# A change to a kernel

A Trainium2 kernel in raw Bass. Each change is traced through the code before it is run; then its result is given, and at the end why.

## The inputs

From the reference program:

~~~python
D_MODEL = 2048
BATCH = 1
SEQ = 256
DEPTH = 2
CHUNK = 64
MIX_A = D_MODEL
MIX_B = D_MODEL
MIX = MIX_A + MIX_B
H_A = 8
DV_A = MIX_A // H_A
DK_A = DV_A // 2
QK_A = H_A * DK_A
H_B = 8
DB = MIX_B // H_B
CONV_W = 4
LRU_C = 8.0
EPS = 1e-6
SEG_SIZES = [2 * QK_A, MIX_A, MIX_A, MIX_A, H_A, H_A, MIX_B, MIX_B]
SPLIT_AT = [int(s) for s in np.cumsum(SEG_SIZES)[:-1]]
N_IN = int(sum(SEG_SIZES))
DEPTH_2 = 4
N_MIXERS = 3
HEAD_DIM = 128
MIX_WIDTH = (3 * D_MODEL) // 4
MIX_HEADS = MIX_WIDTH // HEAD_DIM
MEM_WIDTH = D_MODEL // 4
MEM_HEADS = MEM_WIDTH // HEAD_DIM
BRANCH_WIDTH = MIX_WIDTH + MEM_WIDTH
N_MEM = 256
GMLP_GROUP = 128
Q_BLOCK = 128
DIFF_HEAD_DIM = HEAD_DIM // 2
REL_BUCKETS = 32
REL_MAX_DIST = 128
NEG = -1e30
A_IN = 2 * MIX_WIDTH + MEM_WIDTH + BRANCH_WIDTH
B_IN = 3 * MIX_WIDTH + MIX_HEADS + MEM_WIDTH + BRANCH_WIDTH
C_IN = 3 * MIX_WIDTH + MEM_WIDTH + BRANCH_WIDTH
N_A = (DEPTH_2 + 2) // 3
N_B = (DEPTH_2 + 1) // 3
N_C = DEPTH_2 // 3
def setup_inputs(seed=0):
    out = dict(first_inputs(seed))
    for name, value in second_inputs(seed + 1).items():
        if name != "x":
            out[name + "_2"] = value
    return out
def setup_inputs(seed=0):
    import zlib
    import numpy as np
    out = dict(_drawn_inputs(seed))
    spreads = {}
    factors = {'i_bias': 8.0,
     'head_norm_g': 4.263,
     'b_a': 8.0,
     'b_x': 8.0,
     'mem_norm_g_2': 8.0,
     'mem_q_norm_g_2': 8.0,
     'mem_k_norm_g_2': 8.0,
     'a_ln_g_2': 5.253,
     'a_ln_b_2': 8.0,
     'b_q_norm_g_2': 8.0,
     'b_k_norm_g_2': 8.0,
     'c_q_norm_g_2': 8.0,
     'c_k_norm_g_2': 7.994,
     'c_subln_g_2': 8.0}
    for name, (base, spread) in spreads.items():
        noise = np.random.default_rng([zlib.crc32(name.encode()), seed]).standard_normal(out[name].shape)
        drawn = base * np.exp(spread * noise) if base else spread * noise
        out[name] = __import__('jax').numpy.asarray(drawn.astype(out[name].dtype))
    for name, factor in factors.items():
        out[name] = (out[name] * factor).astype(out[name].dtype)
    return out
~~~

## The kernel

This version passes the check below. Parts that the changes do not touch are left out, as marked.

~~~python
from contextlib import ExitStack
import concourse.bass as bass
import numpy as np
from concourse import mybir
F32 = mybir.dt.float32
F32R = mybir.dt.float32r
ALU = mybir.AluOpType
ACT = mybir.ActivationFunctionType
AX = mybir.AxisListType
P = 128
D = 2048
S = 256
KT = D // P
CH = 512
NB = 8
KB = KT // NB
RING = 4
LEAD = 3
FIRST = 2
EPS = 1e-6
HA = 8
DV = 256
COL_QK, COL_V, COL_O, COL_ZA = 0, 2048, 4096, 6144
COL_G = 8192
COL_XB = 8208
COL_ZB = 10256
MIXW = 1536
MH = 12
NG, HG, QC, LB, LW, BA, BX, LM = 0, 16, 32, 96, 112, 176, 192, 208
NPAR = 224
NG2, MG, MQ, MK_, BQ, BK, CQ, CK, CS = 0, 64, 80, 84, 88, 89, 90, 91, 92
NPAR2 = 93
C_ID, C_TRI, C_CAUSAL, C_BLK, C_BMUL, C_ONE = 0, 128, 384, 768, 1152, 1280
N_CONST = C_ONE + 1
def bucket_onehot():
    oh = np.zeros((32, 384), np.float32)
    first = BUCKET_FIRST
    for r in range(383):
        rel = r - 255
        n = abs(rel)
        b = n if n < 8 else 8 + sum(n >= f for f in first)
        oh[(16 if rel > 0 else 0) + b, r] = 1.0
    return oh
BUCKET_FIRST = (12, 16, 23, 32, 46, 64, 91)
# ... lines 45 to 52 left out
    for base, m in ((C_CAUSAL, causal), (C_BLK, block)):
# ... lines 54 to 58 left out
    def __init__(self, kind, *, l=0, j=0, h=0, hh=0, m=0, p=0, i=0, a=0, r=0, w=0, grp=0,
                 src=None, dst=None, ready=None, kt0=0, gain=None, rs=None, sub=0, store=None, hn=None,
                 taps=0, bias=0, g=None, two=False, cols=0, weights=None, xt=None, chunk=None, mode=None,
                 bank=None, gives=None, at=None, pt=None, ms=None, to=None, form=None, par=0, emptied=None,
                 order=None):
        self.kind = kind
        self.l, self.j, self.h, self.hh, self.m, self.p = l, j, h, hh, m, p
        self.i, self.a, self.r, self.w, self.grp = i, a, r, w, grp
        self.src, self.ready, self.dst, self.kt0, self.gain, self.store = src, ready, dst, kt0, gain, store
        self.rs, self.sub, self.taps, self.bias, self.to = rs, sub, taps, bias, to
        self.two, self.cols, self.weights = two, cols, weights
        self.hn, self.g, self.xt, self.chunk, self.at, self.pt, self.ms = hn, g, xt, chunk, at, pt, ms
        self.mode, self.bank, self.gives = mode, bank, gives
        self.form, self.par, self.emptied, self.order = form, par, emptied, order
BANKS = {
# ... lines 74 to 78 left out
    "wst": {"tr": "ws_out"},
}
EMPTIED = {"hn": "hn_out", "vt": "vt_out", "cq": "cq_x", "cx": "cx_x", "mv": "mv_out", "to": "to_out",
           "gt": "gt_out", "zb": "zb_out", "ge": "ge_o", "ox": "ox_out"}
TIMES = {"ge_o": 2, "ge_x": 2, "ge_y": 2, "ge_t": 2}
class Plan:
    def __init__(self):
        self.slots = []
        self.at = {}
        self.chunks = 0
        self.blocks = 0
        self.emptier = [None, None]
    def here(self):
        return len(self.slots)
    def piece(self, slot, kind, **kw):
        p = Piece(kind, **kw)
        self.at.setdefault(slot, []).append(p)
        return p
    def empty(self, n):
        self.slots += [None] * n
    def chunk(self, weights, form, src, kind, need=None, order=None, **kw):
        par = self.chunks % 2
        c = Piece("chunk", weights=weights, form=form, src=src, par=par, emptied=self.emptier[par],
                  order=order or range(NB))
        self.chunks += 1
        for i in range(NB):
            self.slots.append((c, i, self.blocks, (need or {}).get(i)))
            self.blocks += 1
        c.done = self.blocks
        e = self.piece(self.here(), kind, chunk=c, **kw)
        self.emptier[par] = (EMPTIED[kind], e)
        return e
    def close(self):
        self.empty(max(self.at) + 1 - self.here())
        count, last, holder, used = {}, {}, {}, {}
        for s in range(self.here()):
            here = self.at.setdefault(s, [])
            here.sort(key=lambda p: p.kind not in EMPTIED)
            if self.slots[s]:
                used[self.slots[s][0].src] = self.slots[s][2] + 1
            for p in here:
                p.n = count.get(p.kind, 0)
                count[p.kind] = p.n + 1
                p.last = dict(last)
                p.used = dict(used)
                p.prev = {}
                banks = {p.bank: p.gives} if p.kind == "lg" else BANKS.get(p.kind, {})
                for bank, signal in banks.items():
                    p.prev[bank] = holder.get(bank)
                    holder[bank] = (signal, p)
                last[p.kind] = p
        return self
def make_plan():
    pl = Plan()
    def tp(slot, src, ready, dst, kt0, gain):
        return pl.piece(slot, "tp", src=src, ready=ready, dst=dst, kt0=kt0, gain=gain)
    def tiles(pieces, signal="tp_lo", where=(0, 2, 4, 6)):
        return {i: (signal, p) for i, p in zip(where, pieces)}
# ... lines 137 to 148 left out
    xt = []
    assert pl.here() == FIRST
    for i in range(4):
        hn = pl.chunk(("w_mem_kv_2", i, 0, 0), "tok", "y", "hn", need=tiles(mem_tp) if i == 0 else None,
                      rs="m", sub=4)
# ... lines 154 to 159 left out
    for l in range(2):
        base = pl.here()
# ... lines 162 to 174 left out
        ya, lr = [], []
# ... lines 176 to 199 left out
        def lru_gate(p):
            pl.chunk(("w_in", l, COL_ZB + CH * p, 0), "feat", "u", "zb")
            pl.piece(pl.here() + 4, "lrz", l=l, p=p)
            lr.append(pl.piece(pl.here() + 5, "lry", l=l, p=p))
# ... lines 204 to 212 left out
            lru_gate(p)
        h0 = pl.here()
        xt = []
        for j in range(4):
            ox = pl.chunk(("w_out", l, CH * j, D), "tok", "y", "ox", j=j, store=False,
                          need=tiles(lr, "yb_lo") if j == 0 else None)
            pl.piece(pl.here(), "sq", j=j, ready=("ox_out", ox))
            if l == 0:
                xt.append(tp(pl.here() + 1, "x%d" % j, ("ox_out", ox), "u", 4 * j, ("par", NPAR + NG + 4 * j, 1)))
    pl.piece(h0 + 12, "load_fg")
# ... lines 223 to 230 left out
    for i in range(4):
        kind = "ABCA"[i]
# ... lines 233 to 235 left out
        base = pl.here()
        pl.piece(base + 1, "load_kv", i=i)
        need = tiles(xt)
        def gate(grp):
            pl.chunk(w_in + (col_g + CH * grp, 0), "tok", "u", "gt")
        def queries(col, sub, gain, dst, need=None):
            hn = pl.chunk(w_in + (col, 0), "tok", "u", "hn", need=need, rs="x", sub=sub)
            pl.piece(pl.here() + 2, "qt", hn=hn, gain=gain, dst=dst, store=None)
        def attention(mode, grp, slot):
            late = mode == "C"
            for j in range(4):
                s = slot + 3 * j
                if late:
                    pl.piece(s - 2, "cb", h=4 * grp + j)
                at = [pl.piece(s + m, "lm" if mode == "mem" else "lg", mode=mode, j=j, h=4 * grp + j, m=m,
                               bank="nm" if m else "sc", i=i, gives="lg_l") for m in range(2 if late else 1)]
                for m, a in enumerate(at):
                    pl.piece(s + 1 + m, "ex", mode=mode, m=m, at=[a])
                pt = pl.piece(s + 2 + late, "pt", mode=mode, at=at)
                end = s + 3 + late
                pl.piece(end, "pv", mode=mode, j=j, at=at, pt=pt)
            if late:
                pl.piece(end, "fc")
            fi = pl.piece(end + 1 + late, "fi")
            return tp(end + 2 + late, "o", ("fi_out", fi), "y", 4 * grp, ("par2", CS, 0) if late else None)
        if kind == "A":
            pl.piece(base + 2, "wst", a=i // 3, r=0)
            pl.piece(base + 3, "wst", a=i // 3, r=1)
# ... lines 264 to 269 left out
                pl.piece(pl.here() + 2 + j, "ln", a=i // 3, j=j)
            queries(col_mq, 4, ("par2", MQ + i, "mem"), "qt")
            gate(3)
            tm = attention("mem", 3, pl.here() - NB + 3)
            ts = []
            for grp in range(3):
                pl.chunk(w_in + (CH * grp, 0), "tok", "u", "ge", to=("ug", grp))
                gate(grp)
                sv = pl.piece(pl.here() + 1, "sv", grp=grp)
                ts.append(tp(pl.here() + 3, "o", ("sv_out", sv), "y", 4 * grp, None))
        else:
            queries(col_mq, 4, ("par2", MQ + i, "mem"), "qt", need=need)
            pl.piece(base + 3, "rs", dst="x")
            gate(3)
            tm = attention("mem", 3, pl.here() - NB + 3)
            if kind == "B":
                pl.piece(base + 4, "rx")
                pl.piece(base + 20, "gates_w", cols=MH, weights=("b_w_in_2", 0, 3 * MIXW))
                g = pl.piece(base + 23, "gates_mm", xt=xt[3])
                pl.piece(base + 26, "gates_in", g=g, l=2, two=False)
                pl.piece(base + 28, "gates_row", g=g, two=False)
                pl.piece(base + 30, "gates_sum", two=False)
            ts = []
            sub, gq, gk = (4, BQ, BK) if kind == "B" else (8, CQ, CK)
            for grp in range(3):
# ... lines 295 to 300 left out
        need = tiles([ts[0], ts[1], tm, ts[2]])
        order = [0, 1, 2, 3, 6, 7, 4, 5]
        xt = []
        for j in range(4):
            ox = pl.chunk(("w_out_2", i, CH * j, 0), "tok", "y", "ox", j=j, store=i == 3,
                          need=need if j == 0 else None, order=order if j == 0 else None)
            if i < 3:
                pl.piece(pl.here(), "sq", j=j, ready=("ox_out", ox))
                xt.append(tp(pl.here() + 1, "x%d" % j, ("ox_out", ox), "u", 4 * j,
                             ("par2", NG2 + 16 * (i + 1) + 4 * j, 1)))
    return pl.close()
def log1p_poly(x, s, s2, acc, step, parts=(0, 1)):
    def run(v):
        if 0 in parts:
            step(v.tensor_scalar(s, x, 2.0, None, ALU.add))
            step(v.reciprocal(s, s))
            step(v.tensor_tensor(s, s, x, ALU.mult))
            step(v.tensor_tensor(s2, s, s, ALU.mult))
            step(v.tensor_scalar(acc, s2, 1.0 / 19, None, ALU.mult))
        if 1 not in parts:
            return
        for k in (17, 15, 13, 11, 9, 7, 5, 3):
            step(v.scalar_tensor_tensor(out=acc, in0=acc, scalar=1.0 / k, in1=s2, op0=ALU.add, op1=ALU.mult))
        step(v.scalar_tensor_tensor(out=acc, in0=acc, scalar=1.0, in1=s, op0=ALU.add, op1=ALU.mult))
        step(v.tensor_scalar(acc, acc, 2.0, None, ALU.mult))
    return run
def program(nc, A, out):
    pl = make_plan()
    V, SC_E, T, G = nc.vector, nc.scalar, nc.tensor, nc.gpsimd
    with ExitStack() as ctx:
        def sb(name, shape, dt=F32):
            return ctx.enter_context(nc.sbuf_tensor(name, shape, dt))
        def bank(name, n):
            return ctx.enter_context(nc.psum_tensor(name, [P, n, 512], F32))
        sems = {}
        def sem(name):
            if name not in sems:
                sems[name] = ctx.enter_context(nc.semaphore(name))
            return sems[name]
        RAW = sb("weights_raw", [P, RING, KB, CH])
        WH = sb("weights_hi", [P, RING, KB, CH], F32R)
        WL = sb("weights_lo", [P, RING, KB, CH], F32R)
        ACTS = {"u": (sb("u_hi", [P, KT, S], F32R), sb("u_lo", [P, KT, S], F32R)),
                "y": (sb("y_hi", [P, KT, S], F32R), sb("y_lo", [P, KT, S], F32R))}
        X = sb("x_rows", [P, 2, D])
        CST = sb("constants_sb", [P, N_CONST])
        PAR = sb("params_one", [P, 2 * NPAR])
        PAR2 = sb("params_two", [P, NPAR2])
        PARQ = sb("query_gains", [P, NPAR2])
        SM = sb("smalls", [P, 256])
        QKB = sb("qk_tiles", [P, 4096])
        W = sb("work", [P, 13824])
        ACC = bank("acc", 4)
        TR = bank("tr", 2)
        SCB = bank("sc", 1)
        NMB = bank("nm", 1)
        kvd = nc.dram_tensor("kv_scratch", [4, 2, P, 1024], F32).ap()
        tbd = nc.dram_tensor("bias_scratch", [MH, P, 384], F32).ap()
        def view(t, at, *dims):
            n = int(np.prod(dims))
            v = t[:, at:at + n]
            if len(dims) == 2:
                v = v.rearrange("p (a b) -> p a b", b=dims[1])
            if len(dims) == 3:
                v = v.rearrange("p (a b c) -> p a b c", b=dims[1], c=dims[2])
            return v
        ID = CST[:, C_ID:C_ID + P]
        ONE = CST[:, C_ONE:C_ONE + 1].to_broadcast([P, P])
        TZ = view(W, 0, 2, 512)
        SZ = view(W, 1024, 2, 512)
        O = view(W, 2048, 2, 512)
        JK = view(W, 3072, 512)
        VB4 = view(W, 3584, 2, 2, 257)
        TO = view(W, 4612, 2, 512)
        E = view(W, 5636, 384)
        PTM = view(W, 6020, 384)
        XP = view(W, 6404, 4, 259)
        CV = view(W, 7440, 4, 256)
        ZB = view(W, 8464, 4, 256)
        TRB = view(W, 9488, 4, 256)
        TIB = view(W, 10512, 4, 256)
        SQB = view(W, 11536, 4, 256)
        ZT = view(W, 12560, 4, 256)
        ROWS_L = view(W, 10512, 7, 256)
        WGR_L = view(W, 8464, KT, 16)
        QT = view(W, 3584, 4, 256)
        KTB = view(W, 4608, 4, 256)
        VB = view(W, 5632, 2, 512)
        WGR_B = view(W, 5632, KT, 16)
        WGH = ACTS["y"][0][:, 0:8].rearrange("p k (a b) -> p (k a) b", b=P)
        WGL = ACTS["y"][1][:, 0:8].rearrange("p k (a b) -> p (k a) b", b=P)
        SQ = view(W, 6656, 2, 512)
        NBUF = view(W, 7680, 2, 512)
        LBM = [view(W, 8704, 384), view(W, 12560, 384)]
        PB = [view(W, 9216, 512), view(W, 9728, 512)]
        PTB = view(W, 10240, 512)
        BT = [view(W, 10752, 256), view(W, 11008, 256)]
        BM = [view(W, 11264, 384), view(W, 11776, 384)]
        ROWS_B = view(W, 11776, 7, 256)
        TBV = view(W, 12560, 384)
        TBL = view(W, 12160, MH)
        OH = view(W, 12944, 384)
        LNG = view(W, 3584, MIXW)
        LNB = view(W, 5120, MIXW)
        UG = view(W, 4608, 2, 512)
        WS = view(W, 7680, MH, P)
        GX = view(W, 9728, 512)
        GT = view(W, 3072, 512)
        VG = view(W, 10752, 2, MIXW)
        WAX = view(QKB, 2048, 2, 4, 256)
        FG = view(QKB, 0, D)
        MK = view(QKB, 2048, 4, 256)
        MV = view(QKB, 3072, 2, 512)
        WT = view(QKB, 0, MH, P)
        BSR = view(QKB, 1536, P)
        BST = view(QKB, 1664, MH)
        DG = view(W, 5636, 2, P)
        DG_B = view(W, 9216, 2, P)
        RB = sb("rms_rows", [P, S])
        MGT = sb("mem_gains", [P, 16])
        MGR = view(W, 640, P)
        DECAY = sb("lru_decay", [P, 2, 16])
        at = [0]
        def small(n):
            at[0] += n
            return SM[:, at[0] - n:at[0]]
        SSQ = small(8)
        MS = small(2)
        RSTD = {"x": small(2), "m": small(2)}
        HALF = {"x": small(2), "m": small(2)}
        SS = small(16)
        PWH = small(16)
        TW = small(16)
        DEN = small(4)
        R4 = small(4)
        R2 = small(4)
        ST_FLAT = small(36)
        ST = ST_FLAT[:, 0:24].rearrange("p (a b) -> p a b", b=6)
        MVS = small(8).rearrange("p (a b) -> p a b", b=2)
        VV = small(4)
        PW4 = small(4)
        SC4 = small(4)
        GC = small(32)
        NMX = small(4)
        SMX = small(4)
        RR = small(4)
        NLAM = small(1)
        LAMS = small(2)
        MH_ = small(16)
        GB = small(6)
        def wait(eng, name, p):
            if isinstance(p, Piece):
                p = (p.n + 1) * TIMES.get(name, 1)
            if p:
                eng.wait_ge(sem(name), p)
        def ref(eng, r):
            if r is not None:
                wait(eng, r[0], r[1])
        block = ctx.enter_context(nc.Block())
        def gate_cols(w, raw, cols):
            if cols == MH:
                return w[:, :, 0:MH], raw[:, :, 0:MH]
            return (w[:, :, 0:64].rearrange("p k (g c) -> p k g c", c=32)[:, :, :, 0:HA],
                    raw.rearrange("p k (g c) -> p k g c", c=HA))
        def w_rows(weights, row0, rows, cols):
            name, l, col = weights
            return A[name][l][row0:row0 + rows, col:col + cols]
        def done(p):
            return p.chunk.done
        def param(gain, k):
            if gain[0] == "mg":
                return MGT[:, gain[1] + k:gain[1] + k + 1]
            if gain[0] == "par":
                return PAR[:, gain[1] + k:gain[1] + k + 1]
            c = gain[1] + (k if gain[2] == 1 else 0)
            return PAR2[:, c:c + 1]
        def acc(p):
            return ACC[:, 2 * p.chunk.par:2 * p.chunk.par + 2, :]
# ... lines 479 to 496 left out
        def _(pool):
            G.memset(MH_, -0.5).then_inc(sem("pool_const"), 1)
            pool.dma_start(CST[:, C_TRI:], A["consts"][:, C_TRI:]).then_inc(sem("par_in"), 16)
            PR = view(W, 0, 5, P)
# ... lines 501 to 525 left out
            LAMB = view(W, 1024, 256)
# ... lines 527 to 532 left out
            def power(src, dst, ready, p, gives, extra=None):
                wait(pool, ready, p)
                G.tensor_tensor(dst, src, MH_[:, 0:src.shape[1]], ALU.pow).then_inc(sem(gives), 1)
# ... lines 536 to 605 left out
        def stored(p):
            n_ = 0
            for q in ("qt", "vt"):
                r = p.last.get(q)
                while r is not None:
                    n_ += bool(r.store)
                    r = r.last.get(q)
            return n_
        @block.scalar
        def _(act):
            def split(b):
                act.wait_ge(sem("loaded%d" % (b % RING)), 16 * (b // RING + 1))
                if b >= RING:
                    act.wait_ge(sem("mm_done"), b - RING + 1)
                SC_E.activation(WH[:, b % RING], RAW[:, b % RING], ACT.Copy).then_inc(sem("hi_done"), 1)
            steps = [0]
            def step(ins):
                steps[0] += 1
                ins.then_inc(sem("act_step"), 1)
                act.wait_ge(sem("act_step"), steps[0])
            def tanh(dst, src, **kw):
                return SC_E.activation(dst, src, ACT.Tanh, **kw)
            act.dma_start(MGR[0:16], A["mem_norm_g_2"].rearrange("(k p) -> k p", p=P)).then_inc(sem("mg_in"), 16)
            for n in range(pl.here()):
# ... lines 630 to 635 left out
                for p in pl.at[n]:
# ... lines 637 to 668 left out
                    elif k == "hn":
                        act.wait_ge(sem("mm_done"), done(p))
                        wait(act, "rs_hr", last["rs"])
                        wait(act, "hn_red", last.get("hn"))
                        for t in range(2):
                            i = SC_E.activation(SQ[:, t], acc(p)[:, t], ACT.Square, scale=RSTD[p.rs][:, t:t + 1])
                        i.then_inc(sem("hn_sq"), 1)
                    elif k == "qt":
# ... lines 677 to 688 left out
                        if p.store:
                            wait(act, "qt_out", p)
                            act.dma_start(kvd[p.store[1], 0], view(W, 4608, 1024)).then_inc(sem("kv_st"), 16)
                    elif k == "vt":
                        act.wait_ge(sem("mm_done"), done(p))
# ... lines 694 to 717 left out
                    elif k == "gates_row":
                        R = ROWS_L if p.two else ROWS_B
# ... lines 720 to 722 left out
                    elif k == "gates_sum":
                        R = ROWS_L if p.two else ROWS_B
                        h = HA if p.two else MH
                        wait(act, "gl_b", p)
                        if p.two:
                            SC_E.activation(R[0:h, 4], R[0:h, 4], ACT.Exp, scale=-1.0).then_inc(sem("gl_x"), 1)
                    elif k == "mv":
                        act.wait_ge(sem("mm_done"), done(p))
                        wait(act, "rs_hr", last["rs"])
                        wait(act, "mo_pe", last.get("mo"))
# ... lines 733 to 736 left out
                    elif k == "to":
                        act.wait_ge(sem("mm_done"), done(p))
                        wait(act, "mo_out", last.get("mo"))
                        for t in range(2):
                            i = tanh(TO[:, t], acc(p)[:, t], scale=HALF["x"][:, t:t + 1])
                        i.then_inc(sem("to_out"), 1)
                    elif k == "gt":
                        act.wait_ge(sem("mm_done"), done(p))
                        wait(act, "rs_hr", last["rs"])
                        wait(act, "gt_out", last.get("gt"))
                        for t in range(2):
                            i = tanh(TZ[:, t], acc(p)[:, t], scale=HALF["x"][:, t:t + 1])
                        i.then_inc(sem("gt_t"), 1)
                    elif k == "ms":
# ... lines 751 to 785 left out
                    elif k == "ex":
                        k = p.at[0].kind
                        wait(act, k + "_mx", p.at[0])
                        wait(act, "pt_pe", last.get("pt"))
                        if k == "lm":
                            parts = [(SCB[:, 0, 0:256], slice(0, 256)), (SCB[:, 0, 256:512], slice(256, 512))]
                        else:
                            parts = [(LBM[p.m][:, 0:128], slice(0, 128)), (LBM[p.m][:, 128:384], slice(128, 384))]
                        for t, (src, c) in enumerate(parts):
                            i = SC_E.activation(PB[p.m][:, c], src, ACT.Exp, bias=NMX[:, 2 * p.m + t:2 * p.m + t + 1],
                                                accum_out=SMX[:, 2 * p.m + t:2 * p.m + t + 1])
                        i.then_inc(sem(k + "_exp"), 1)
                    elif k == "pt":
                        wait(act, "pt_pe", p)
                        wait(act, "pv_pe", last.get("pv"))
                        n_ = 512 if p.mode == "mem" else 384
                        SC_E.activation(PTB[:, 0:n_], TR[:, 0, 0:n_], ACT.Copy).then_inc(sem("pt_out"), 1)
                    elif k == "ge":
                        act.wait_ge(sem("mm_done"), done(p))
                        wait(act, "rs_hr", last["rs"])
                        for t in range(2):
                            q = 2 * p.n + t
                            if q:
                                act.wait_ge(sem("ge_o"), q)
                            SC_E.activation(GX, acc(p)[:, t], ACT.Copy, scale=RSTD["x"][:, t:t + 1]).then_inc(sem("ge_x"), 1)
                            act.wait_ge(sem("ge_y"), q + 1)
                            tanh(GT, GT, scale=0.7978845608028654).then_inc(sem("ge_t"), 1)
                    elif k == "ox" and p.store:
                        wait(act, "ox_out", p)
                        act.dma_start(out[0].rearrange("(t p) d -> p t d", p=P)[:, :, CH * p.j:CH * p.j + CH],
                                      X[:, :, CH * p.j:CH * p.j + CH]).then_inc(sem("stored"), 16)
            act.wait_ge(sem("stored"), 64)
        @block.vector
        def _(dve):
            steps = [0]
            def step(ins):
                steps[0] += 1
                ins.then_inc(sem("dve_step"), 1)
                dve.wait_ge(sem("dve_step"), steps[0])
            def split(b):
                dve.wait_ge(sem("hi_done"), b + 1)
                V.tensor_tensor(WL[:, b % RING], RAW[:, b % RING], WH[:, b % RING].bitcast(F32),
                                ALU.subtract).then_inc(sem("lo_done"), 1)
            def stt(dst, a, scalar, b, op0, op1):
                return V.scalar_tensor_tensor(out=dst, in0=a, scalar=scalar, in1=b, op0=op0, op1=op1)
            for n in range(pl.here()):
# ... lines 832 to 837 left out
                for p in pl.at[n]:
# ... lines 839 to 843 left out
                    elif k == "params":
# ... lines 845 to 848 left out
                        PL = PAR[:].rearrange("p (l c) -> p l c", l=2)
# ... lines 850 to 854 left out
                        LAMB = view(W, 1024, 4, 64)
# ... lines 856 to 904 left out
                        V.tensor_reduce(SS[:, 0:m], view(W, 6656, m, d), AX.X, ALU.add).then_inc(sem("hn_red"), 1)
# ... lines 906 to 956 left out
                    elif k == "gates_in":
                        wait(dve, "gm_pe", p.g)
                        wait(dve, "rx_out", last["rx"])
                        R = ROWS_L if p.two else ROWS_B
# ... lines 961 to 969 left out
                    elif k == "gates_row":
                        wait(dve, "gr_in", last["gates_in"])
                        R = ROWS_L if p.two else ROWS_B
# ... lines 973 to 978 left out
                    elif k == "gates_sum":
                        R = ROWS_L if p.two else ROWS_B
# ... lines 981 to 998 left out
                        i.then_inc(sem("gt_out"), 1)
# ... lines 1000 to 1048 left out
                        i.then_inc(sem("zb_out"), 1)
# ... lines 1050 to 1076 left out
                        i.then_inc(sem("ox_out"), 1)
# ... lines 1078 to 1087 left out
                    elif k == "lg":
                        wait(dve, "lg_pe", p)
                        wait(dve, "lg_exp", last["lg"].last.get("lg") if p.mode == "C" and p.n > MH else last.get("lg"))
                        src = (NMB if p.m else SCB)[:, 0, 0:384]
                        if p.mode == "B":
# ... lines 1093 to 1096 left out
                        lb, c = LBM[p.m], 2 * p.m
                        V.tensor_tensor(lb, src, mask, ALU.add).then_inc(sem("lg_l"), 1)
                        wait(dve, "lg_l", p)
                        V.tensor_reduce(NMX[:, c:c + 1], lb[:, 0:128], AX.X, ALU.max, negate=True)
                        V.tensor_reduce(NMX[:, c + 1:c + 2], lb[:, 128:384], AX.X, ALU.max, negate=True).then_inc(sem("lg_mx"), 1)
                    elif k == "pt":
                        q = p.at[-1]
                        wait(dve, q.kind + "_exp", q)
                        if p.mode == "C":
                            step(V.reciprocal(RR, SMX))
                            step(stt(RR[:, 2:4], RR[:, 2:4], NLAM, SMX[:, 0:2], ALU.mult, ALU.mult))
                            cs = (slice(0, 128), slice(128, 384))
                            for t in range(2):
                                i = stt(PB[0][:, cs[t]], PB[1][:, cs[t]], RR[:, 2 + t:3 + t], PB[0][:, cs[t]], ALU.mult, ALU.add)
                            i.then_inc(sem("pt_r"), 1)
                        else:
                            V.reciprocal(RR[:, 0:2], SMX[:, 0:2]).then_inc(sem("pt_r"), 1)
                    elif k == "pv":
                        wait(dve, "pv_pe", p)
                        wait(dve, "pt_r", p.pt)
                        if p.j == 0:
                            wait(dve, "tp_pe", last.get("tp"))
                        for t in range(2):
                            o = O[:, t, 128 * p.j:128 * p.j + 128]
# ... lines 1121 to 1123 left out
                    elif k == "fc":
                        wait(dve, "pv_out", last["pv"])
                        step(V.tensor_tensor(SQ, O, O, ALU.mult))
                        step(V.tensor_reduce(SS[:, 0:8], view(W, 6656, 8, 128), AX.X, ALU.add))
                        V.tensor_scalar(SS[:, 0:8], SS[:, 0:8], 1.0 / 128, EPS, ALU.mult, ALU.add).then_inc(sem("fc_ss"), 1)
                        wait(dve, "fc_pw", p)
                        o8 = view(W, 2048, 8, 128)
                        step(V.tensor_tensor(o8, o8, PWH[:, 0:8].unsqueeze(2).to_broadcast([P, 8, 128]), ALU.mult))
                    elif k == "fi":
                        wait(dve, "pv_out", last["pv"])
                        wait(dve, "gt_out", last["gt"])
                        for t in range(2):
                            i = stt(O[:, t], O[:, t], HALF["x"][:, t:t + 1], SZ[:, t], ALU.mult, ALU.mult)
                        i.then_inc(sem("fi_out"), 1)
                    elif k == "ge":
                        for t in range(2):
                            q = 2 * p.n + t
                            dve.wait_ge(sem("ge_x"), q + 1)
                            step(V.tensor_tensor(GT, GX, GX, ALU.mult))
                            step(V.tensor_scalar(GT, GT, 0.044715, 1.0, ALU.mult, ALU.add))
                            V.tensor_tensor(GT, GT, GX, ALU.mult).then_inc(sem("ge_y"), 1)
                            dve.wait_ge(sem("ge_t"), q + 1)
                            dst = VG[:, t, CH * p.to[1]:CH * p.to[1] + CH] if p.to[0] == "vg" else UG[:, t]
                            stt(dst, GT, 1.0, GX, ALU.add, ALU.mult).then_inc(sem("ge_o"), 1)
                    elif k == "lst":
                        wait(dve, "ge_o", last["ge"])
                        for t in range(2):
                            i = V.bn_stats(ST_FLAT[:, 18 * t + 6 * p.j:18 * t + 6 * p.j + 6], VG[:, t, CH * p.j:CH * p.j + CH])
# ... lines 1152 to 1191 left out
                        i.then_inc(sem("sv_out"), 1)
        @block.tensor
        def _(pe):
            def split3(dst, hi_l, lo_l, hi_r, lo_r, start, stop, **kw):
                T.matmul(dst, hi_l, hi_r, start=start, stop=False, **kw)
                T.matmul(dst, hi_l, lo_r, start=False, stop=False, **kw)
                return T.matmul(dst, lo_l, hi_r, start=False, stop=stop, **kw)
            for n in range(pl.here()):
# ... lines 1200 to 1221 left out
                for p in pl.at[n]:
# ... lines 1223 to 1229 left out
                    elif k == "params":
                        pe.wait_ge(sem("par_in"), 16 * N_PAR_DMA)
                        PR = view(W, 0, 5, P)
# ... lines 1233 to 1293 left out
                    elif k in ("lm", "lg"):
# ... lines 1295 to 1300 left out
                        else:
                            d0, d1 = (0, P) if p.mode == "B" else (64 * p.m, 64 * p.m + 64)
                            dst = (NMB if p.m else SCB)[:, 0]
                            if p.mode == "B":
                                wait(pe, "gl_b", last["gates_sum"])
                            for t in range(2):
                                nk = P * (t + 1)
# ... lines 1308 to 1314 left out
                                                 start=False, stop=True)
                        m.then_inc(sem(k + "_pe"), 1)
                    elif k == "pt":
                        wait(pe, "pt_r", p)
                        for q in range(4 if p.mode == "mem" else 3):
                            m = T.transpose(TR[:, 0, P * q:P * q + P], PB[0][:, P * q:P * q + P], ID)
                        m.then_inc(sem("pt_pe"), 1)
                    elif k == "pv":
                        wait(pe, "pt_out", p.pt)
                        if p.mode == "mem":
                            vv, parts = MV, ((0, ((0, 0), (1, 1))), (1, ((2, 0), (3, 1))))
                        else:
                            wait(pe, "vt_out", last["vt"])
                            vv, parts = VB, ((0, ((0, 0),)), (1, ((1, 0), (2, 1))))
                        for t, terms in parts:
# ... lines 1330 to 1333 left out
                    elif k == "wst":
                        pe.wait_ge(sem("ws_in"), 32 * (p.a + 1))
                        for j in range(8 - 4 * p.r):
                            m = T.transpose(TR[:, j // 4, P * (j % 4):P * (j % 4) + P], WS[:, 8 * p.r + j], ID)
# ... lines 1338 to 1348 left out
HEAD = 128
LAM_INIT = 0.8 - 0.6 * float(np.exp(-0.3 * 2))
N_PAR_DMA = 26
_INS = ["x", "norm_g", "w_in", "i_bias", "f_bias", "qk_conv", "head_norm_g", "lru_conv_w", "lru_conv_b", "w_a",
# ... lines 1353 to 1356 left out
def kernel(**inputs):
# ... lines 1358 to 1364 left out
    for name, a in given.items():
        arrays[f"in_{name}_dram"] = a
        args[name] = nc.dram_tensor(f"in_{name}_dram", a.shape, mybir.dt.from_np(a.dtype), kind="ExternalInput").ap()
    out = nc.dram_tensor("out_dram", (1, S, D), F32, kind="ExternalOutput").ap()
# ... lines 1369 to 1372 left out
~~~

## The check

Each version is built for the chip and then run in the instruction-level simulator with its race detector on. The run must end, and the outputs must be finite and agree with the reference within bounds. A version can fail by a data race, a semaphore race, a deadlock, NaN or inf, wrong values, a read of memory that it has not written, or a refusal by the build. The simulator fills memory that was never written with NaN and refuses most reads of bytes that still belong to an earlier tile. The race detector takes semaphore waits and drains, with what follows from them, as order. Queue order serves between TensorE's matmuls and transposes, except in the row-tile case below; on another engine it does not order a compute instruction's write after an earlier compute instruction's read, whatever the distance. It also counts as data races, when nothing orders them, two engines on one PSUM bank and 32-partition quadrant, reads included; two matmuls from different row tiles of one tiling mode into one bank and quadrant; and two Pool instructions in which different Q7 cores both read or both write the same 16 partitions, the cores being counted from each operand's start partition. A wait on an engine's compute instruction covers its earlier compute instructions. Most reads of SBUF or PSUM bytes last written under another tensor's name are refused, padding included.

## Change 1, to the kernel above

~~~diff
--- before.py
+++ after.py
@@ -79,7 +79,7 @@
     "wst": {"tr": "ws_out"},
 }
 EMPTIED = {"hn": "hn_out", "vt": "vt_out", "cq": "cq_x", "cx": "cx_x", "mv": "mv_out", "to": "to_out",
-           "gt": "gt_out", "zb": "zb_out", "ge": "ge_o", "ox": "ox_out"}
+           "gt": "gt_out", "zb": "zb_out", "ge": "ge_x", "ox": "ox_out"}
 TIMES = {"ge_o": 2, "ge_x": 2, "ge_y": 2, "ge_t": 2}
 class Plan:
     def __init__(self):
@@ -108,6 +108,26 @@
         e = self.piece(self.here(), kind, chunk=c, **kw)
         self.emptier[par] = (EMPTIED[kind], e)
         return e
+    def pair(self, a, b, ends, need=None):
+        cs = []
+        for weights, form, src, kind, kw in (a, b):
+            par = self.chunks % 2
+            cs.append(Piece("chunk", weights=weights, form=form, src=src, par=par, emptied=self.emptier[par],
+                            order=kw.pop("order", None) or range(NB)))
+            self.chunks += 1
+        out, start = [], 0
+        for end in ends:
+            for c, (_, _, _, kind, kw) in zip(cs, (a, b)):
+                for i in range(start, end):
+                    self.slots.append((c, i, self.blocks, (need or {}).get(i) if c is cs[0] else None))
+                    self.blocks += 1
+                if end == NB:
+                    c.done = self.blocks
+                    e = self.piece(self.here(), kind, chunk=c, **kw)
+                    self.emptier[c.par] = (EMPTIED[kind], e)
+                    out.append((e, self.here()))
+            start = end
+        return out
     def close(self):
         self.empty(max(self.at) + 1 - self.here())
         count, last, holder, used = {}, {}, {}, {}
@@ -213,10 +233,14 @@
             lru_gate(p)
         h0 = pl.here()
         xt = []
+        oxs = pl.pair(*((("w_out", l, CH * j, D), "tok", "y", "ox", dict(j=j, store=False)) for j in range(2)),
+                      (6, 8), need=tiles(lr, "yb_lo"))
         for j in range(4):
-            ox = pl.chunk(("w_out", l, CH * j, D), "tok", "y", "ox", j=j, store=False,
-                          need=tiles(lr, "yb_lo") if j == 0 else None)
-            pl.piece(pl.here(), "sq", j=j, ready=("ox_out", ox))
+            if j >= 2:
+                ox = pl.chunk(("w_out", l, CH * j, D), "tok", "y", "ox", j=j, store=False)
+                oxs.append((ox, pl.here()))
+            ox, o = oxs[j]
+            pl.piece(o, "sq", j=j, ready=("ox_out", ox))
             if l == 0:
                 xt.append(tp(pl.here() + 1, "x%d" % j, ("ox_out", ox), "u", 4 * j, ("par", NPAR + NG + 4 * j, 1)))
     pl.piece(h0 + 12, "load_fg")
@@ -240,24 +264,25 @@
             pl.chunk(w_in + (col_g + CH * grp, 0), "tok", "u", "gt")
         def queries(col, sub, gain, dst, need=None):
             hn = pl.chunk(w_in + (col, 0), "tok", "u", "hn", need=need, rs="x", sub=sub)
-            pl.piece(pl.here() + 2, "qt", hn=hn, gain=gain, dst=dst, store=None)
+            pl.piece(pl.here() + 3, "qt", hn=hn, gain=gain, dst=dst, store=None)
         def attention(mode, grp, slot):
             late = mode == "C"
             for j in range(4):
-                s = slot + 3 * j
+                s = slot + (3 + late) * j
                 if late:
                     pl.piece(s - 2, "cb", h=4 * grp + j)
                 at = [pl.piece(s + m, "lm" if mode == "mem" else "lg", mode=mode, j=j, h=4 * grp + j, m=m,
                                bank="nm" if m else "sc", i=i, gives="lg_l") for m in range(2 if late else 1)]
                 for m, a in enumerate(at):
                     pl.piece(s + 1 + m, "ex", mode=mode, m=m, at=[a])
-                pt = pl.piece(s + 2 + late, "pt", mode=mode, at=at)
+                pr = pl.piece(s + 2, "pr", mode=mode, at=at)
+                pt = pl.piece(s + 2 + late, "pt", mode=mode, at=at, pt=pr)
                 end = s + 3 + late
-                pl.piece(end, "pv", mode=mode, j=j, at=at, pt=pt)
+                pl.piece(end, "pv", mode=mode, j=j, at=at, pt=pt, ms=pr)
             if late:
                 pl.piece(end, "fc")
-            fi = pl.piece(end + 1 + late, "fi")
-            return tp(end + 2 + late, "o", ("fi_out", fi), "y", 4 * grp, ("par2", CS, 0) if late else None)
+            fi = pl.piece(end + 2, "fi")
+            return tp(end + 4, "o", ("fi_out", fi), "y", 4 * grp, ("par2", CS, 0) if late else None)
         if kind == "A":
             pl.piece(base + 2, "wst", a=i // 3, r=0)
             pl.piece(base + 3, "wst", a=i // 3, r=1)
@@ -270,25 +295,25 @@
                 pl.piece(pl.here() + 2 + j, "ln", a=i // 3, j=j)
             queries(col_mq, 4, ("par2", MQ + i, "mem"), "qt")
             gate(3)
-            tm = attention("mem", 3, pl.here() - NB + 3)
+            tm = attention("mem", 3, pl.here() - NB + 4)
             ts = []
             for grp in range(3):
                 pl.chunk(w_in + (CH * grp, 0), "tok", "u", "ge", to=("ug", grp))
                 gate(grp)
                 sv = pl.piece(pl.here() + 1, "sv", grp=grp)
-                ts.append(tp(pl.here() + 3, "o", ("sv_out", sv), "y", 4 * grp, None))
+                ts.append(tp(pl.here() + 4, "o", ("sv_out", sv), "y", 4 * grp, None))
         else:
             queries(col_mq, 4, ("par2", MQ + i, "mem"), "qt", need=need)
             pl.piece(base + 3, "rs", dst="x")
             gate(3)
-            tm = attention("mem", 3, pl.here() - NB + 3)
+            tm = attention("mem", 3, pl.here() - NB + 4)
             if kind == "B":
                 pl.piece(base + 4, "rx")
-                pl.piece(base + 20, "gates_w", cols=MH, weights=("b_w_in_2", 0, 3 * MIXW))
-                g = pl.piece(base + 23, "gates_mm", xt=xt[3])
-                pl.piece(base + 26, "gates_in", g=g, l=2, two=False)
-                pl.piece(base + 28, "gates_row", g=g, two=False)
-                pl.piece(base + 30, "gates_sum", two=False)
+                pl.piece(base + 22, "gates_w", cols=MH, weights=("b_w_in_2", 0, 3 * MIXW))
+                g = pl.piece(base + 25, "gates_mm", xt=xt[3])
+                pl.piece(base + 28, "gates_in", g=g, l=2, two=False)
+                pl.piece(base + 30, "gates_row", g=g, two=False)
+                pl.piece(base + 32, "gates_sum", two=False)
             ts = []
             sub, gq, gk = (4, BQ, BK) if kind == "B" else (8, CQ, CK)
             for grp in range(3):
@@ -301,12 +326,16 @@
         need = tiles([ts[0], ts[1], tm, ts[2]])
         order = [0, 1, 2, 3, 6, 7, 4, 5]
         xt = []
+        oxs = pl.pair(*((("w_out_2", i, CH * j, 0), "tok", "y", "ox", dict(j=j, store=i == 3, order=order))
+                        for j in range(2)), (6, 8), need=need)
         for j in range(4):
-            ox = pl.chunk(("w_out_2", i, CH * j, 0), "tok", "y", "ox", j=j, store=i == 3,
-                          need=need if j == 0 else None, order=order if j == 0 else None)
+            if j >= 2:
+                ox = pl.chunk(("w_out_2", i, CH * j, 0), "tok", "y", "ox", j=j, store=i == 3)
+                oxs.append((ox, pl.here()))
+            ox, o = oxs[j]
             if i < 3:
-                pl.piece(pl.here(), "sq", j=j, ready=("ox_out", ox))
-                xt.append(tp(pl.here() + 1, "x%d" % j, ("ox_out", ox), "u", 4 * j,
+                pl.piece(o, "sq", j=j, ready=("ox_out", ox))
+                xt.append(tp(o + 1, "x%d" % j, ("ox_out", ox), "u", 4 * j,
                              ("par2", NG2 + 16 * (i + 1) + 4 * j, 1)))
     return pl.close()
 def log1p_poly(x, s, s2, acc, step, parts=(0, 1)):
@@ -404,8 +433,8 @@
         LNB = view(W, 5120, MIXW)
         UG = view(W, 4608, 2, 512)
         WS = view(W, 7680, MH, P)
-        GX = view(W, 9728, 512)
-        GT = view(W, 3072, 512)
+        GX = [view(W, 9728, 512), TZ[:, 0]]
+        GT = [view(W, 3072, 512), TZ[:, 1]]
         VG = view(W, 10752, 2, MIXW)
         WAX = view(QKB, 2048, 2, 4, 256)
         FG = view(QKB, 0, D)
@@ -670,6 +699,7 @@
                         act.wait_ge(sem("mm_done"), done(p))
                         wait(act, "rs_hr", last["rs"])
                         wait(act, "hn_red", last.get("hn"))
+                        wait(act, "fc_ss", last.get("fc"))
                         for t in range(2):
                             i = SC_E.activation(SQ[:, t], acc(p)[:, t], ACT.Square, scale=RSTD[p.rs][:, t:t + 1])
                         i.then_inc(sem("hn_sq"), 1)
@@ -744,6 +774,7 @@
                         act.wait_ge(sem("mm_done"), done(p))
                         wait(act, "rs_hr", last["rs"])
                         wait(act, "gt_out", last.get("gt"))
+                        wait(act, "ge_o", last.get("ge"))
                         for t in range(2):
                             i = tanh(TZ[:, t], acc(p)[:, t], scale=HALF["x"][:, t:t + 1])
                         i.then_inc(sem("gt_t"), 1)
@@ -803,13 +834,16 @@
                     elif k == "ge":
                         act.wait_ge(sem("mm_done"), done(p))
                         wait(act, "rs_hr", last["rs"])
-                        for t in range(2):
-                            q = 2 * p.n + t
-                            if q:
-                                act.wait_ge(sem("ge_o"), q)
-                            SC_E.activation(GX, acc(p)[:, t], ACT.Copy, scale=RSTD["x"][:, t:t + 1]).then_inc(sem("ge_x"), 1)
-                            act.wait_ge(sem("ge_y"), q + 1)
-                            tanh(GT, GT, scale=0.7978845608028654).then_inc(sem("ge_t"), 1)
+                        wait(act, "gt_out", last.get("gt"))
+                        for t in range(2):
+                            if p.n:
+                                act.wait_ge(sem("ge_o"), 2 * p.n - 1 + t)
+                            SC_E.activation(GX[t], acc(p)[:, t], ACT.Copy, scale=RSTD["x"][:, t:t + 1])
+                            SC_E.activation(GT[t], acc(p)[:, t], ACT.Square, scale=RSTD["x"][:, t:t + 1]
+                                            ).then_inc(sem("ge_x"), 1)
+                        for t in range(2):
+                            act.wait_ge(sem("ge_y"), 2 * p.n + t + 1)
+                            tanh(GT[t], GT[t], scale=0.7978845608028654 * 0.044715).then_inc(sem("ge_t"), 1)
                     elif k == "ox" and p.store:
                         wait(act, "ox_out", p)
                         act.dma_start(out[0].rearrange("(t p) d -> p t d", p=P)[:, :, CH * p.j:CH * p.j + CH],
@@ -1099,7 +1133,7 @@
                         wait(dve, "lg_l", p)
                         V.tensor_reduce(NMX[:, c:c + 1], lb[:, 0:128], AX.X, ALU.max, negate=True)
                         V.tensor_reduce(NMX[:, c + 1:c + 2], lb[:, 128:384], AX.X, ALU.max, negate=True).then_inc(sem("lg_mx"), 1)
-                    elif k == "pt":
+                    elif k == "pr":
                         q = p.at[-1]
                         wait(dve, q.kind + "_exp", q)
                         if p.mode == "C":
@@ -1113,7 +1147,7 @@
                             V.reciprocal(RR[:, 0:2], SMX[:, 0:2]).then_inc(sem("pt_r"), 1)
                     elif k == "pv":
                         wait(dve, "pv_pe", p)
-                        wait(dve, "pt_r", p.pt)
+                        wait(dve, "pt_r", p.ms)
                         if p.j == 0:
                             wait(dve, "tp_pe", last.get("tp"))
                         for t in range(2):
@@ -1137,14 +1171,12 @@
                         i.then_inc(sem("fi_out"), 1)
                     elif k == "ge":
                         for t in range(2):
-                            q = 2 * p.n + t
-                            dve.wait_ge(sem("ge_x"), q + 1)
-                            step(V.tensor_tensor(GT, GX, GX, ALU.mult))
-                            step(V.tensor_scalar(GT, GT, 0.044715, 1.0, ALU.mult, ALU.add))
-                            V.tensor_tensor(GT, GT, GX, ALU.mult).then_inc(sem("ge_y"), 1)
-                            dve.wait_ge(sem("ge_t"), q + 1)
+                            dve.wait_ge(sem("ge_x"), 2 * p.n + t + 1)
+                            stt(GT[t], GT[t], 1.0 / 0.044715, GX[t], ALU.add, ALU.mult).then_inc(sem("ge_y"), 1)
+                        for t in range(2):
+                            dve.wait_ge(sem("ge_t"), 2 * p.n + t + 1)
                             dst = VG[:, t, CH * p.to[1]:CH * p.to[1] + CH] if p.to[0] == "vg" else UG[:, t]
-                            stt(dst, GT, 1.0, GX, ALU.add, ALU.mult).then_inc(sem("ge_o"), 1)
+                            stt(dst, GT[t], 1.0, GX[t], ALU.add, ALU.mult).then_inc(sem("ge_o"), 1)
                     elif k == "lst":
                         wait(dve, "ge_o", last["ge"])
                         for t in range(2):
@@ -1315,7 +1347,10 @@
                                                  start=False, stop=True)
                         m.then_inc(sem(k + "_pe"), 1)
                     elif k == "pt":
-                        wait(pe, "pt_r", p)
+                        if p.mode == "C":
+                            wait(pe, "pt_r", p.pt)
+                        else:
+                            wait(pe, p.at[0].kind + "_exp", p.at[0])
                         for q in range(4 if p.mode == "mem" else 3):
                             m = T.transpose(TR[:, 0, P * q:P * q + P], PB[0][:, P * q:P * q + P], ID)
                         m.then_inc(sem("pt_pe"), 1)
~~~

### Trace

1. The hunks in order.
 - `EMPTIED["ge"]` changes from `ge_o` to `ge_x`: the ACC pair is released after ScalarE's reads.
 - `pair` interleaves two chunks in pieces of 6 and 2 blocks; it sets slots, `done` and emptier.
 - The two `w_out` loops in the diff use `pair` for j=0,1.
 - `queries`: qt moves from +2 to +3.
 - `attention`: stride 3+late, new piece `pr`, fi at end+2, tp at end+4.
 - mem attention starts one slot later, the o-tp goes to +4, and the kind B gates move by 2.
 - GX and GT become two buffers, the second ones in TZ (W 0..1023).
 - ScalarE hn waits `fc_ss`; gt waits `ge_o`; ge is rewritten.
 - VectorE `pt` becomes `pr`, pv waits through `p.ms`, ge is rewritten.
 - TensorE `pt` waits on exp unless the mode is C.

2. `pair` parity. `self.chunks % 2` is taken for a, then b, so they use parities 0 and 1 or the reverse. Each `emptied` is read from `self.emptier[par]` before either is replaced, so both name earlier chunks. The slots run a0-5, b0-5, a6-7, b6-7. `done` for a is blocks after 14, for b after 16. PSUM groups of a and b lie in different banks, `2 * par` and up, so a `first_mm` clear in one does not touch the other. The start flag must come from i == 0 and stop from i == 7; those lines (1200 to 1221) are left out, but slots carry i as before. `order` indexes KB groups.

3. `kw.pop("order", None) or range(NB)`: the list is truthy; the pop changes the dict before `self.piece(..., **kw)`, and the kw is the same dict object, so `order` is not passed twice. In the first use, dict(j, store) has no order. `need` goes only to a, at i in 0, 2, 4, 6. Chunk b's block i comes after a's block i for every i: b0-5 after a's waits 0, 2, 4; b6-7 after a's wait 6. TensorE is in order, so the waits cover b. Order for b is the same list, so index-to-tile mapping agrees; for `w_out` both use range. Chunks 2 and 3 come later still.

4. Pieces against slots. `e` for a is at `self.here()` after a7, thus start+14; for b start+16. `out` stores the slot. In the l loop, `sq` goes at o. tp for l==0 stays at `pl.here() + 1`, where here is now the end of chunk b for j=0 and j=1, since j=2's chunk is added only at its own iteration. So tp x0 and x1 both land at h0+17, tp x2 at h0+25, x3 at h0+33. Two pieces at one slot are sorted stably and run in order. Does tp x0 at h0+17 depend on something wrong? It overwrites "u" tiles 0-3 while ox chunks read "y"; no clash. Its `ready` is ox_out of a, at h0+14. Good. In the second part, tp is at o+1: +15 for x0, +17 for x1.

5. The last chunk's `used` map: `used[src] = slots[s][2] + 1`, by block, monotonic in slots; unaffected by interleaving. tp x0 at slot +15 writes "u", last used by the earlier gate chunks; the ox chunks read "y". Fine.

6. `load_fg` sits at h0+12. It loads FG into QKB 0..2047 perhaps; its wait is in left-out lines. The slot total of the four ox chunks stays 32. No move there.

7. `last["sq"]`-type counts: sq j order is 0..3 by slots 14, 16, 24, 32, so `p.n` follows j. `ox_out` counts: ox at 14, 16, 24, 32. Each engine goes by slots, same order. Good.

8. Can the interleaving starve ACC? Chunk a waits for `emptier[par]` at its i == 0, and b's at slot 6. The emptied piece of b is the chunk before the pair (its parity equals b's), whose piece is at slot start+0. TensorE at slot start+6 waits for ScalarE/VectorE, which handle that piece at slot start+0. For a, the emptied piece is at start-8. After the pair, chunk 2 has a's parity and waits on a's `ox_out` (piece at +14), reached at slot +16. VectorE in slot order reaches slot 14 after its split duties. Chunk 3 waits on b's at +16. No cycle.

9. Emptier for the second pair with kind A: the last chunks are ge grp 2 and gt grp 2. The ge `ge_x` wait uses TIMES 2: `(p.n+1)*2`. The new ScalarE code increments `ge_x` once per t, two per piece, after both reads of that t. The Copy lacks an increment, but the Square following has one and a wait on an engine's compute instruction covers its earlier compute instructions. So ACC release after both t is right. VectorE reads no ACC in ge now: it reads GT and GX only. Good.

10. ge arithmetic. Old: u = x + 0.044715 x^3, tanh(0.79788 u). New: GT = x^2 from Square with scale (Square(scale*in) = x^2), then (x^2 + 1/0.044715)*x times 0.79788*0.044715 gives the same. The final (tanh+1)*x is unchanged.

11. ge buffers. GX[1], GT[1] are TZ[:,0], TZ[:,1] = W 0..511, 512..1023. Who else uses W 0..1023? gt (TZ), the params PR/`MGR` early on. Writes by ge: ScalarE waits `gt_out` of the last gt, and VectorE reads TZ in gt before `gt_out`. The last gt is found by slot order, through `p.last`. gt writes wait `ge_o` for the last ge with TIMES 2, so both t are consumed. Does another piece use W 0..1023, such as `zb`/gates in part one? `ge` is far later. "A read of bytes last written under another tensor's name" concerns tensors, and W is one tensor.

12. ge's own rewriting. For p.n=0 no wait is made; GX[0] at 9728..10239 and GT[0] at W 3072..3583. For n≥1: t=0 waits ge_o ≥ 2n-1, meaning the t=0 stt of piece n-1 is done (value 2(n-1)+1 = 2n-1). t=1 waits 2n, t=1 done. Right. GX[0] overlaps PB[1] (9728..10239) and GT[0] is JK (3072..3583). PB[1] is used by mode C, and mem `pt` only reads PB[0], yet mem writes `PB[p.m][:, c]` with c up to 512, m=0: 9216..9727. PTB at 10240 does not overlap. So GX[0] is as before. JK's users are VectorE/ScalarE in sq perhaps; JK as scratch on `sq` pieces: sq of j=3 at the end of a layer, ge much later, after `rs_hr`, which depends on sq's sums. Order of JK use: next-layer sq writes JK after ge's last read of GT[0] by VectorE; if sq is on ScalarE, which line orders it after VectorE's last stt? sq waits `ox_out` from VectorE, later than ge_o in VectorE's stream. If on VectorE, queue order does not itself order a write after an earlier read, but VectorE's next waits on other semaphores that follow from that. Also ge's first new write to GT[0] comes now from ScalarE, where formerly VectorE wrote it first. In the first ge after sq: if sq ran on ScalarE with JK as junk, ordering of ScalarE write after ScalarE write: `rs_hr` follows from the rs piece on VectorE/Pool after sq's result. If on VectorE, `rs_hr` again follows SSQ. Closed by `wait(act, "rs_hr", last["rs"])`.

13. Kind A at i=3 uses ge after i=2 (mode C); PB[1] written by ScalarE, read by VectorE in `pr`; ge comes after `rs_hr` of layer 3, following ox of layer 2, which follows all pr. Good. In kind A with ge vg chunks first: order of pieces (left out 264 to 269) presumably three ge to vg, with lst. Then queries, gate(3), attention mem, ge ug. Does the attention mem overlap GX[0] or VG? VG is 10752.. to 13823 and PTB ends 10751. Fine. GT[0] 3072 versus QT 3584..: no. UG at 4608..5631, KTB not used in A.

14. UG hazard: ge grp n writes UG; sv grp n reads UG (VectorE, sv at +1 after gate). UG writer is VectorE's stt. Previous sv read UG on VectorE. A VectorE write after a VectorE read needs more than queue order; formerly the `step` calls on GT lay between with waits on their completion. Those step waits covered the earlier sv reads. Now: before the stt to UG, VectorE waits `ge_t` for q+1, coming from ScalarE after `ge_y` from a VectorE stt issued after the sv instructions (sv grp n-1 sits in VectorE's stream before ge n?). sv slot: pl.here()+1 after gate; next ge piece is at +8. So yes, sv precedes. ge_y increment from a VectorE instruction after sv implies earlier instructions done; then `ge_t` brings it back. Ordered.

15. VG similarly: vg pieces write different CH columns; layer 3's VG writes come after layer 2's things. Same `ge_t` chain.

16. ge read-write on VectorE: `stt(GT[t], GT[t], ..., GX[t])` in place; then ScalarE in-place tanh after `ge_y`; then the final stt reads after `ge_t`. ScalarE's tanh reads GT, whose last write is VectorE's. ScalarE's next Copy into GX[t] waits `ge_o`. All ordered. Deadlock: ScalarE issues t=0,1 copies, VectorE ge_y t0, t1, ScalarE tanh t0, t1, VectorE stt. No cycle. ScalarE at ge waits `gt_out` of the last gt, and VectorE handles gt at an earlier slot. gt waits `ge_o` of an earlier ge. Good. GT[0] in `ge_x` wait: `dve.wait_ge(sem("ge_x"), 2n+t+1)`. Good.

17. ACC banks: ScalarE reads ACC in ge while TensorE works on the other parity; TensorE overwrites after ge_x. Fine. ACC reads by ScalarE happen twice from PSUM, legal.

18. hn: `wait(act, "fc_ss", last.get("fc"))`. SQ at 6656..7679 is written by VectorE fc and read by its reduce before fc_ss. The incrementing instruction is the tensor_scalar after a `step`. `last.get("fc")` is by slot; is there deadlock? fc at an earlier slot on VectorE. Fine. Conversely, fc writes SQ after VectorE's own hn reduce. Fine, `hn_red` piece's ordering: VectorE write after VectorE read of hn reduce; between them VectorE waits (pr, pv) follow later increments of its own, e.g. `lg_l` self-wait.

19. Attention timeline, mem: s = slot+3j; lm s, ex s+1, pr s+2, pt s+2, pv s+3. Within one slot, engines differ, so order pr/pt in a slot: appended pr, then pt. For C: s = slot+4j: cb s-2, lg0 s, lg1 s+1, ex0 s+1, ex1 s+2, pr s+2, pt s+3, pv s+4; next lg0 at s+4. At slot s+2, ex1 is ScalarE and pr VectorE waiting `lg_exp` of at[-1]; at slot s+2 fine. At slot s+4: pv of j and lg of j+1 in one slot. Piece order by append: pv(j) appended before lg(j+1). TensorE does pv then lg. VectorE's pv waits pv_pe, fine.

20. `last` use in ex: `wait(act, "pt_pe", last.get("pt"))`. ex writes PB[m] after the previous pt has transposed PB[0]. For C: ex0 of j+1 at s+5, pt(j) at s+3: covered. PB[1] is read by pr(j); pt waits pt_r from pr, so PB[1] read done. For mem/B: ex(j+1) at s+4, pt(j) at s+2. Good. SMX: written by ex (accum_out) and read by pr's reciprocal. Formerly pt_pe implied pt_r, which implied the reciprocal had read SMX. Now, outside C, TensorE `pt` waits only on the exp, so `pt_pe` no longer implies the reciprocal read SMX. Question: can ex(j+1) on ScalarE write SMX[:,0:2] before VectorE's reciprocal of j reads it? ex(j+1) waits `lg_mx`/`lm_mx` of at(j+1), from VectorE's reduces at slot s+3, issued after pr(j) at s+2 on VectorE. That increment covers the reciprocal. Closed by `wait(act, k + "_mx", p.at[0])`. lm's VectorE code (1078 to 1087) is left out, but it must raise `lm_mx` from VectorE as NMX is filled by it.

21. RR: pr(j+1) writes RR[:,0:2] at slot s+5 while pv(j) reads RR on VectorE at s+3 (as scalar). VectorE write after VectorE read: in between, lm(j+1) at s+3 follows or precedes pv(j)? pv(j) at slot s+3 appended before lm(j+1). So VectorE stream: pv(j), lm(j+1), pr(j+1). pr waits exp(j+1), which follows lm_mx after pv(j). Ordered. For C: pv(j) at s+4, lg0(j+1) at s+4; pr(j+1) at s+6 waits lg_exp. pv(j) uses maybe RR[:,0:1] (mode C). Ordered.
 But across groups or modes: the first pr of a following group comes after a lg/lm of that group, which must come after the last pv in VectorE order. Does a group's end overlap the next group's start? Stride 4 for C: 4 heads take 16 slots plus; the group's starting slots are in left-out lines 295 to 300, unchanged in the diff but unseen.

22. Overlap test with slots. In kind B/C, mem attention starts at pl.here()-NB+4 where here is after queries and gate: base+16, so slot base+12, j spans 12, 15, 18, 21; lm base+21, pt base+23, pv base+24, fi base+26, tp base+28. qt at base+11 (queries end base+8, +3). Good: qt precedes lm at base+12. Then groups: grp chunks from base+16. qt of group 0 (overwrites QT) must follow lm(j=3) at base+21. If each grp has hn k? `queries` for q ends at base+24, so qt at base+27: after. Or k first: writes KTB. Vt writes VB at 5632. Fine. The gates: WGR_B at W 5632..; gates_w base+22, mm base+25, in 28, row 30, sum 32. `g` uses y_hi as WGH? `WGH = ACTS["y"][0][:, 0:8]`: y tiles 0..7 hold gate weights, read by gates_mm before tp of grp 0 writes y 0..3. That first tp comes far later, after 3 or 4 chunks (32 slots or more from base+16). tp mem writes y tiles 12..15 at base+28, disjoint. VB written by vt of group 0 must follow WGR_B's use: gates_w at base+22 reads it; where is vt? If chunks are q, k, v, gate or similar, v ends base+40 at third, base+32 second, base+24 if first. The rx/load waits are unseen; the forecast treats moves of 2 as chosen with this in mind. ROWS_B overlaps BM[1]; not used in B's lg before sum.

23. Gates at 25 use PSUM: gates_mm probably uses TR or NMB/SCB. `BANKS` prev tracking handles reuse by slot order at lines partly unseen. gates_mm formerly at 23 with pt slots at slot 11+... now pt at base+14, 17, 20, 23 and pv 15, 18, 21, 24, lm 12, 15, 18, 21. Formerly pt at 13, 16, 19, 22 and gates at 23, after pv at 23. Now pv at 24, gates 25. The shift by 2 keeps the gates after the attention, with VectorE's gates_in at 28 by tp/fi. `prev` is computed in close by slot with append order ties; `sort` puts emptying kinds first. Do engines wait for prev of each bank? `BANKS` lists `pt` under some signal perhaps `pt_out`. "pr" is not in BANKS: `BANKS.get(p.kind, {})` gives {}. Correct, it touches no bank.

24. `pt_r` count. VectorE increments pt_r once per pr; pr.n per kind "pr"; wait `pt_r` with p.ms = pr (pv), p.pt = pr (pt in C). ScalarE `pt` waits pt_pe p and pv_pe last. Counts agree. Is any other piece waiting on "pt_r" with pt in hidden lines? Possibly; pt.n equals pr.n since both are issued in equal sequence, so no break.

25. Non-C `pt` on TensorE: waits `wait(pe, p.at[0].kind + "_exp", p.at[0])`. `lg_exp` counts: ScalarE increments once per ex, of kind k. For lg pieces n counts lg pieces; in mode B one per head; ex count matches. For C ordering: lg0, lg1 → ex0, ex1. lg_exp with B then C: equal counts. Does PE's removed wait carry anything else? Old pt_r came from VectorE after the exp; it also implied VectorE's earlier instructions, e.g. the copying out of TR bank by tp or others: those hazards are handled by `prev`. The TR[:,0] bank overwritten by pt: the preceding holder (ScalarE `pt_out` or `qt_out`) has a wait. The line for it is in the left-out generic area (1223 to 1229 or 1200 to 1221), as pt's branch itself shows no such wait and pt_r never covered ScalarE's `pt_out`. So it must be generic.

26. But the VectorE `lg` wait `lg_exp` for `last["lg"].last.get("lg") if p.mode == "C" and p.n > MH`: LBM[m] is rewritten for j+1 after ex two lg earlier. p.n for the first C is 12; n=12 uses last.get("lg") = 11, n=13 (m=1): last is 12, its last is 11: fine, LBM[1] not yet used. n=14 writes LBM[0] with exp of 12 done. NMX and LBM reads both then covered. At n=14 VectorE at s+4 comes after pr. Good.

27. LBM[1] at W 12560; TBV there too, built by earlier pieces; not altered. `cb` at s-2 with stride 4: BM[?] two buffers. cb(j+1) at s+2, between lg1(j) s+1 and lg0(j+1) s+4. Formerly stride 3: cb(j+1) at s+1. Later, so safer; still after nothing needed. Does the first cb at slot-2 fall after the previous group's last? Its pre-slot is unaltered unless the previous group's tail grew: C tail was slot+9+4=13 for pv, fc 13, fi 15, tp 16; now pv at 12+4=16, fc 16, fi 18, tp 20. If a group period is 32 slots (q,k,v,gate chunks), the next group's lg starts 32 later and qt etc. after. The last group's tp: slot+20 against the need in ox: `need = tiles([ts[0], ts[1], tm, ts[2]])` places ts[2] at i=6 with where (0,2,4,6). The first ox block starts at group end g. If attention slot is like pl.here()-NB+k: mem uses here-4, i.e. tp at here-4+9+3+4 = here+12. For kind C if slot = here-NB+3 = here-5 (unseen), tp at here+15. TensorE must perform block i=6 of a at slot here+6 (pair's ends (6,8): a0-5 at here..+5, b0-5 at here+6..+11, a6 at here+12) while waiting for tp ts[2]'s `tp_lo`.

28. That is the deadlock question: a block waiting at slot S for a tp piece at slot > S hangs, because TensorE does the tp's transposes at the later slot in its own stream. For kind A: the last sv at here+1 and tp at here+4, block a6 at here+12; fine. For mem tm at i=4: done long before. In kind A the mem attention tp is at base_here+12; three ge/gate follow, 48 slots. Fine. For B: late=0, pv end = slot+9+3 = slot+12, fi slot+14, tp slot+16. With a6 at here+12, hang unless slot ≤ here-4 (same slot: block versus pieces order matters). For C: tp slot+20, needing slot ≤ here-8 or -9. The old counts: B tp at end+2 = slot+14; C tp slot+9+4+3 = slot+16, with a6 at here+6. So the old code required slot+16 ≤ here+6 or so, thus slot ≤ here-10 for C and here-8 for B (possibly one less). If the slot expression is common, slot ≤ here-10.

29. Using that: with old passing, C slot ≤ here-10, so new tp ≤ here+10, before a6 at here+12. B: slot+16 ≤ here+8. So the pair's later need is what gives room. The delayed block closes it provided slot is not changed, and the diff does not alter lines 295 to 300. Here the passing behaviour supplies a bound on an unseen value, and the new numbers are then recomputed.

30. Same for the first need across layers: `need = tiles(xt)` for the next layer's first chunk: xt[3] at here+1, block i=6 at here+6; xt[0] at o+1 early. In the l=0 to l=1 link: x0, x1 at h0+17, fine. p=2's at h0-16+5. Fine.

31. fi and O reuse across groups: pv j==0 waits tp_pe of last tp. C's O writes for the next group come 16 slots later than tp at +20. `last.get("tp")` for pv j=0 in mem after... B mem: pv0 at base+15, last tp is x3 at base+1. For group 0 in B: last tp is tm at base+28. If group 0's pv0 were before slot base+28 trouble: group 0 attention starts after its k/q/v chunks (at least base+40 less 10), later than tm's fi (base+26). gate overwriting SZ: the next gate's VectorE writes SZ after fi read? gt of group 0 at the group's end, after base+26. For C, fi at slot+18 ≤ here+8; next group's gt piece falls at a chunk end; if gate is the last chunk, 32 later; if first, at here+8: EMPTIED kinds sort first in a slot. With slot = here-10, fi at here+8 would tie with a gt piece at here+8 if gate came first, and gt would overwrite SZ before fi. Old fi was slot+15 = here+5. The order in lines 295 to 300 is unseen. In all shown spots gate comes after queries, so a gate-first group is not supported. QT/KTB rewriting by the next group's qt at here+8+3 = +11 against lg1 of j=3 at slot+13 ≤ here+3: safe. VB by vt: pv(3) at slot+16 = here+6 reads VB; vt of the next group at here+8 earliest, and ScalarE's wait there is unseen. hn's SQ conflict with fc at slot+16 = here+6 against hn at here+8: guarded by the added `fc_ss`. NBUF at 7680 is not touched by fc.

32. fi waits `pv_out` and uses O; after fc's steps. In A/mem, SZ from gate(3) with gt at here (base+16), fi base+26: next gt for A: ge at +8, gate ends +16 = base+32; safe. In A mem attention, tp at end+4 = here+12, and ge piece at here+8 writes TZ after gt_out; sv grp 0 at here+17 writes O? tm read O at here+12 earlier. Fine. TZ in A: ge at here+8 writes TZ; SZ separate (1024). Good. wst at base+2,+3 unaffected.

33. `sv` tp moved to +4 with sv at +1; the next sv's O write is at +17 with its own wait unseen; prior tp earlier. Fine.

34. Weighing. No line shown breaks. The riskiest access is ge's second pair in TZ, closed by `wait(act, "gt_out", last.get("gt"))` and `wait(act, "ge_o", last.get("ge"))`; next the dropped `pt_r` wait, closed by the `_mx` wait in `ex`. The residue is slot placement in lines 295 to 300. A fault, if any, would be a hang or a race there. The forecast is a pass.

Verdict before the run: it passes the check (chance of passing: 77 in 100).

### Result

The version passed the check. It also gave the right result on a Trainium2 chip.

## Why change 1 passed

A near version failed with a data race:

~~~text
RaceCondition: Single-core race (core 0)
WRITE(work) without proper synchronization with prior op READ(work) which is DVE instruction #2307, but this WRITE is only synchronized with DVE instructions through #2303.
Prior Instruction I-11813 : DVE TensorReduce wait:S[dve_step]>=270 out=[dt.float32@smalls_set+18:[[256, 128], [1, 8]]] in=[dt.float32@work_set+6656:[[13824, 128], [128, 8], [1, 128]]] op=AluOpType.add axis=AxisListType.X  update:S[dve_step]++1
[cut]
~~~

From that version to this one (the hunks that bear on the fault; 3 others are left out):

~~~diff
--- before.py
+++ after.py
@@ -700,4 +700,5 @@
                         wait(act, "rs_hr", last["rs"])
                         wait(act, "hn_red", last.get("hn"))
+                        wait(act, "fc_ss", last.get("fc"))
                         for t in range(2):
                             i = SC_E.activation(SQ[:, t], acc(p)[:, t], ACT.Square, scale=RSTD[p.rs][:, t:t + 1])
~~~

The easiest place to break was SQ. `SQ = view(W, 6656, 2, 512)` is scratch both for ScalarE's `hn` Square and for VectorE's `fc`, which squares O into SQ and reduces it. The change stretches mode C attention: with `s = slot + (3 + late) * j`, `fc` moves from slot+13 to slot+16, closer to the next group's `hn`.

The line that holds is `wait(act, "fc_ss", last.get("fc"))`. `fc_ss` is raised by the `tensor_scalar` after the reduce, which is itself closed by `step`, so the Square starts once the reduce has read SQ.

The near version lacks that line. Its message names the read: a TensorReduce of work+6656, shape [8, 128], into smalls, with a `dve_step` increment, which matches `fc`'s reduce. The writer is cut off; it is likely `hn`'s Square, ordered only through DVE #2303 while the read is #2307.

In the earlier kernel, protection likely came through `mm_done`: its matmuls need VectorE's later weight splits, issued after the earlier `fc`. The lines that fix those slots are left out, and that reason was not run.

The rule is the check's, shown in the message: a write must be ordered after an earlier read, by semaphore waits or drains. The Trainium skill likewise says engines synchronize only through semaphores.

The trace in hindsight. Steps 18 and 31 decided it: the SQ conflict between `fc` and the next `hn` was found and closed by `fc_ss`, which is the line whose absence raced in the near version. At least two statements are false, and neither of these changes the verdict. Step 25 says that `pt_r` never covered ScalarE's `pt_out`: VectorE raised `pt_r` after waiting on the exp of the same head, ScalarE issues that `ex` after the previous `pt` copy, and a wait on an engine's compute instruction covers its earlier compute instructions, so `pt_r` did cover it, as the new exp wait does; the step's "must be generic" therefore does not follow. Step 27 first puts a's block i=6 at here+6, its old slot; its own bracket and step 28 have the right here+12. Steps 12, 21, 22, 25, 27, 29 and 31 rest partly on left-out lines; step 29 takes its slot bound from the passing kernel. Step 32's "base+16" for kind A depends on left-out chunks before the queries, though its distances from the end of the gate chunk recount. The pass settles, for the simulator, the doubts over a late transpose hanging block a6 and over slot overlap between groups; the chip's right result is separate evidence.

To carry over. When pieces of a slot schedule are moved later, check each scratch buffer shared by two engines for a semaphore path from the moved reader's last read to the next writer, since an order that came indirectly from other waits may no longer reach it.
